# Filler matmuls on TensorE at the idle stretches of the projection and chunk phases

A Trainium2 kernel in raw Bass, reviewed for correctness before it was run.

## The reference

~~~python
import math
import jax
import jax.numpy as jnp
from jax import lax
import numpy as np
D_MODEL = 1024
BATCH = 1
SEQ = 2048
DEPTH = 1
DEC_BATCH = 1
DEC_SEQ = 64
PAST_LEN = 512
CHUNK = 64
EPS = 1e-6
GLA_HEADS = 4
GLA_DK = 64
GLA_DV = 128
GLA_KW = GLA_HEADS * GLA_DK
GLA_VW = GLA_HEADS * GLA_DV
GLA_RANK = 16
GLA_TAU = 16.0
POOL_WINDOWS = (2, 4, 8, 16)
POOL_GROUPS = 4
POOL_GW = 128
POOL_W = POOL_GROUPS * POOL_GW
POOL_BUF = 15
GDN_HEADS = 4
GDN_DK = 128
GDN_DV = 128
GDN_KW = GDN_HEADS * GDN_DK
GDN_VW = GDN_HEADS * GDN_DV
CONV_W = 4
GDN_CONV_CH = 2 * GDN_KW + GDN_VW
N_BRANCH = 3
SPLIT_SIZES = (GLA_KW, GLA_KW, GLA_VW, GLA_RANK, GLA_VW,
               POOL_W, POOL_W,
               GDN_CONV_CH, GDN_HEADS, GDN_HEADS, GDN_VW,
               N_BRANCH * D_MODEL)
D_IN = sum(SPLIT_SIZES)
kernel_name = 'hybrid_gla_pool_gdn_stream_step'
def _split_points():
    pts, acc = [], 0
    for s in SPLIT_SIZES[:-1]:
        acc += s
        pts.append(acc)
    return tuple(pts)
def rmsnorm(x, g):
    xf = x.astype(jnp.float32)
    r = xf * lax.rsqrt(jnp.mean(xf * xf, axis=-1, keepdims=True) + EPS)
    return (r * g.astype(jnp.float32)).astype(x.dtype)
def head_rmsnorm(o, g):
    B, H, L, DV = o.shape
    o = o.transpose(0, 2, 1, 3)
    r = o * lax.rsqrt(jnp.mean(o * o, axis=-1, keepdims=True) + EPS)
    return (r * g.astype(jnp.float32).reshape(H, DV)).reshape(B, L, H * DV)
def to_heads(a, n):
    B, L, W = a.shape
    return a.reshape(B, L, n, W // n).transpose(0, 2, 1, 3)
def l2norm(a):
    return a * lax.rsqrt(jnp.sum(a * a, axis=-1, keepdims=True) + EPS)
def gla_recurrence(q, k, v, logf, s0):
    B, H, L, DK = q.shape
    DV = v.shape[-1]
    C = min(CHUNK, L)
    n = L // C
    def to_chunks(a):
        return a.reshape(B, H, n, C, a.shape[-1]).transpose(2, 0, 1, 3, 4)
    xs = (to_chunks(q), to_chunks(k), to_chunks(v), to_chunks(logf))
    mask = jnp.tril(jnp.ones((C, C), bool))[:, :, None]
    def step(s, inp):
        qc, kc, vc, fc = inp
        b = jnp.cumsum(fc, axis=2)
        diff = b[:, :, :, None, :] - b[:, :, None, :, :]
        decay = jnp.exp(jnp.where(mask, diff, -jnp.inf))
        att = jnp.einsum('bhid,bhjd,bhijd->bhij', qc, kc, decay)
        o = (jnp.einsum('bhij,bhjv->bhiv', att, vc)
             + jnp.einsum('bhid,bhdv->bhiv', qc * jnp.exp(b), s))
        b_last = b[:, :, -1:, :]
        s = (jnp.exp(b_last[:, :, 0, :])[..., None] * s
             + jnp.einsum('bhjd,bhjv->bhdv', kc * jnp.exp(b_last - b), vc))
        return s, o
    s, o = lax.scan(step, s0, xs)
    o = o.transpose(1, 2, 0, 3, 4).reshape(B, H, L, DV)
    return o, s
def gdn_recurrence(q, k, v, g, beta, s0):
    B, H, L, DK = q.shape
    DV = v.shape[-1]
    C = min(CHUNK, L)
    n = L // C
    q, k, v = (a.reshape(B, H, n, C, a.shape[-1]) for a in (q, k, v))
    g = g.reshape(B, H, n, C)
    beta = beta.reshape(B, H, n, C)
    G = jnp.cumsum(g, axis=-1)
    gdiff = G[..., :, None] - G[..., None, :]
    incl = jnp.tril(jnp.ones((C, C), bool))
    strict = jnp.tril(jnp.ones((C, C), bool), -1)
    dec_incl = jnp.exp(jnp.where(incl, gdiff, -jnp.inf))
    dec_strict = jnp.where(strict, dec_incl, 0.0)
    m = beta[..., :, None] * jnp.einsum('bhnid,bhnjd->bhnij', k, k) * dec_strict
    rhs = jnp.concatenate([beta[..., None] * v, (beta * jnp.exp(G))[..., None] * k], axis=-1)
    sol = lax.linalg.triangular_solve(m + jnp.eye(C, dtype=m.dtype), rhs,
                                      left_side=True, lower=True, unit_diagonal=True)
    u_bar, w = sol[..., :DV], sol[..., DV:]
    a_qk = jnp.einsum('bhnid,bhnjd->bhnij', q, k) * dec_incl
    q_dec = q * jnp.exp(G)[..., None]
    k_dec = k * jnp.exp(G[..., -1:] - G)[..., None]
    g_last = jnp.exp(G[..., -1])
    xs = tuple(jnp.moveaxis(a, 2, 0) for a in (u_bar, w, a_qk, q_dec, k_dec, g_last))
    def step(s, inp):
        ub, wc, ac, qd, kd, gl = inp
        u = ub - jnp.einsum('bhcd,bhdv->bhcv', wc, s)
        o = jnp.einsum('bhcd,bhdv->bhcv', qd, s) + jnp.einsum('bhij,bhjv->bhiv', ac, u)
        s = gl[..., None, None] * s + jnp.einsum('bhcd,bhcv->bhdv', kd, u)
        return s, o
    s, o = lax.scan(step, s0, xs)
    o = jnp.moveaxis(o, 0, 2).reshape(B, H, L, DV)
    return o, s
def short_conv(u, buf, w):
    L = u.shape[1]
    ext = jnp.concatenate([buf.astype(u.dtype), u], axis=1)
    y = ext[:, 0:L] * w[0]
    for i in range(1, CONV_W):
        y = y + ext[:, i:i + L] * w[i]
    return jax.nn.silu(y), ext[:, -(CONV_W - 1):]
def pool_mix(u, buf, offset, pool_w, pool_scale):
    B, L, _ = u.shape
    ext = jnp.concatenate([buf.astype(u.dtype), u], axis=1)
    cs = jnp.cumsum(ext.astype(jnp.float32), axis=1)
    cs = jnp.concatenate([jnp.zeros((B, 1, POOL_W), jnp.float32), cs], axis=1)
    end = cs[:, POOL_BUF + 1:POOL_BUF + 1 + L]
    pos = offset + jnp.arange(L)
    means = []
    for gi, win in enumerate(POOL_WINDOWS):
        sl = slice(gi * POOL_GW, (gi + 1) * POOL_GW)
        start = cs[:, POOL_BUF + 1 - win:POOL_BUF + 1 - win + L, sl]
        cnt = jnp.minimum(pos + 1, win).astype(jnp.float32)[None, :, None]
        means.append((end[..., sl] - start) / cnt)
    d = jnp.concatenate(means, axis=-1) - u.astype(jnp.float32)
    d = d.reshape(B, L, POOL_GROUPS, POOL_GW).astype(u.dtype)
    y = jnp.einsum('blgc,gcd->blgd', d, pool_w).reshape(B, L, POOL_W)
    return y * pool_scale, ext[:, -POOL_BUF:]
def layer(x, s_gla, s_gdn, conv_buf, pool_buf, offset,
          norm_pre, w_in, gla_wf2, gla_bf, gla_norm, gla_wo,
          pool_w, pool_scale, pool_wo,
          gdn_conv, gdn_a_log, gdn_dt_bias, gdn_norm, gdn_wo,
          w_out, norm_post):
    f32 = jnp.float32
    B, L, _ = x.shape
    h = rmsnorm(x, norm_pre)
    proj = jnp.einsum('bld,de->ble', h, w_in)
    (gla_q, gla_k, gla_v, gla_f, gla_z, pool_u, pool_z,
     gdn_qkv, gdn_a, gdn_b, gdn_z, gates) = jnp.split(proj, _split_points(), axis=-1)
    q = to_heads(gla_q, GLA_HEADS).astype(f32) * (GLA_DK ** -0.5)
    k = to_heads(gla_k, GLA_HEADS).astype(f32)
    v = to_heads(gla_v, GLA_HEADS).astype(f32)
    logf = jax.nn.log_sigmoid((gla_f @ gla_wf2 + gla_bf).astype(f32)) / GLA_TAU
    logf = to_heads(logf, GLA_HEADS)
    o, s_gla_new = gla_recurrence(q, k, v, logf, s_gla.astype(f32))
    o = head_rmsnorm(o, gla_norm) * jax.nn.silu(gla_z.astype(f32))
    y_gla = o.astype(x.dtype) @ gla_wo
    pooled, pool_buf_new = pool_mix(pool_u, pool_buf, offset, pool_w, pool_scale)
    y_pool = (pooled * jax.nn.silu(pool_z)) @ pool_wo
    qkv, conv_buf_new = short_conv(gdn_qkv, conv_buf, gdn_conv)
    cq, ck, cv = jnp.split(qkv, (GDN_KW, 2 * GDN_KW), axis=-1)
    q = l2norm(to_heads(cq, GDN_HEADS).astype(f32)) * (GDN_DK ** -0.5)
    k = l2norm(to_heads(ck, GDN_HEADS).astype(f32))
    v = to_heads(cv, GDN_HEADS).astype(f32)
    g = -jnp.exp(gdn_a_log.astype(f32)) * jax.nn.softplus(gdn_a.astype(f32) + gdn_dt_bias.astype(f32))
    beta = jax.nn.sigmoid(gdn_b.astype(f32))
    o, s_gdn_new = gdn_recurrence(q, k, v, g.transpose(0, 2, 1), beta.transpose(0, 2, 1),
                                  s_gdn.astype(f32))
    o = head_rmsnorm(o, gdn_norm) * jax.nn.silu(gdn_z.astype(f32))
    y_gdn = o.astype(x.dtype) @ gdn_wo
    gts = jax.nn.sigmoid(gates.astype(f32)).reshape(B, L, N_BRANCH, D_MODEL)
    merged = gts[:, :, 0] * y_gla + gts[:, :, 1] * y_pool + gts[:, :, 2] * y_gdn
    y = merged.astype(x.dtype) @ w_out
    x = x + rmsnorm(y, norm_post)
    return (x, s_gla_new.astype(x.dtype), s_gdn_new.astype(x.dtype),
            conv_buf_new.astype(x.dtype), pool_buf_new.astype(x.dtype))
def setup_inputs(seed: int = 0) -> dict:
    key = jax.random.key(seed)
    ks = jax.random.split(key, 24)
    f32 = jnp.float32
    def nrm(k, shape, scale):
        return jax.random.normal(k, shape, f32) * scale
    dt = jnp.exp(jax.random.uniform(ks[21], (DEPTH, GDN_HEADS), f32, math.log(1e-3), math.log(1e-1)))
    return {
        'x_prompt': nrm(ks[0], (BATCH, SEQ, D_MODEL), 1.0),
        'x_sample': nrm(ks[1], (DEC_BATCH, DEC_SEQ, D_MODEL), 1.0),
        'state_gla': nrm(ks[2], (DEPTH, DEC_BATCH, GLA_HEADS, GLA_DK, GLA_DV), 0.3),
        'state_gdn': nrm(ks[3], (DEPTH, DEC_BATCH, GDN_HEADS, GDN_DK, GDN_DV), 0.1),
        'cache_gdn_conv': nrm(ks[4], (DEPTH, DEC_BATCH, CONV_W - 1, GDN_CONV_CH), 1.0),
        'cache_pool': nrm(ks[5], (DEPTH, DEC_BATCH, POOL_BUF, POOL_W), 1.0),
        'norm_pre': 1.0 + nrm(ks[6], (DEPTH, D_MODEL), 0.05),
        'w_in': nrm(ks[7], (DEPTH, D_MODEL, D_IN), D_MODEL ** -0.5),
        'gla_wf2': nrm(ks[8], (DEPTH, GLA_RANK, GLA_KW), GLA_RANK ** -0.5),
        'gla_bf': nrm(ks[9], (DEPTH, GLA_KW), 0.1),
        'gla_norm': 1.0 + nrm(ks[10], (DEPTH, GLA_VW), 0.05),
        'gla_wo': nrm(ks[11], (DEPTH, GLA_VW, D_MODEL), GLA_VW ** -0.5),
        'pool_w': nrm(ks[12], (DEPTH, POOL_GROUPS, POOL_GW, POOL_GW), POOL_GW ** -0.5),
        'pool_scale': 1.0 + nrm(ks[13], (DEPTH, POOL_W), 0.1),
        'pool_wo': nrm(ks[14], (DEPTH, POOL_W, D_MODEL), POOL_W ** -0.5),
        'gdn_conv': nrm(ks[15], (DEPTH, CONV_W, GDN_CONV_CH), CONV_W ** -0.5),
        'gdn_a_log': jnp.log(jax.random.uniform(ks[16], (DEPTH, GDN_HEADS), f32, 1.0, 16.0)),
        'gdn_dt_bias': dt + jnp.log(-jnp.expm1(-dt)),
        'gdn_norm': 1.0 + nrm(ks[17], (DEPTH, GDN_VW), 0.05),
        'gdn_wo': nrm(ks[18], (DEPTH, GDN_VW, D_MODEL), GDN_VW ** -0.5),
        'w_out': nrm(ks[19], (DEPTH, D_MODEL, D_MODEL), D_MODEL ** -0.5),
        'norm_post': 1.0 + nrm(ks[20], (DEPTH, D_MODEL), 0.05),
    }
def reference(x_prompt, x_sample, state_gla, state_gdn, cache_gdn_conv, cache_pool,
              norm_pre, w_in, gla_wf2, gla_bf, gla_norm, gla_wo,
              pool_w, pool_scale, pool_wo,
              gdn_conv, gdn_a_log, gdn_dt_bias, gdn_norm, gdn_wo,
              w_out, norm_post):
    dtp = x_prompt.dtype
    bp = x_prompt.shape[0]
    yp, ys = x_prompt, x_sample
    p_gla, p_gdn, p_conv, p_pool = [], [], [], []
    s_gla, s_gdn, s_conv, s_pool = [], [], [], []
    for i in range(DEPTH):
        lp = (norm_pre[i], w_in[i], gla_wf2[i], gla_bf[i], gla_norm[i], gla_wo[i],
              pool_w[i], pool_scale[i], pool_wo[i],
              gdn_conv[i], gdn_a_log[i], gdn_dt_bias[i], gdn_norm[i], gdn_wo[i],
              w_out[i], norm_post[i])
        yp, a, b, c, d = layer(yp,
                               jnp.zeros((bp, GLA_HEADS, GLA_DK, GLA_DV), dtp),
                               jnp.zeros((bp, GDN_HEADS, GDN_DK, GDN_DV), dtp),
                               jnp.zeros((bp, CONV_W - 1, GDN_CONV_CH), dtp),
                               jnp.zeros((bp, POOL_BUF, POOL_W), dtp),
                               0, *lp)
        p_gla.append(a); p_gdn.append(b); p_conv.append(c); p_pool.append(d)
        ys, a, b, c, d = layer(ys, state_gla[i], state_gdn[i], cache_gdn_conv[i], cache_pool[i],
                               PAST_LEN, *lp)
        s_gla.append(a); s_gdn.append(b); s_conv.append(c); s_pool.append(d)
    return (yp, ys,
            jnp.stack(p_gla), jnp.stack(p_gdn), jnp.stack(p_conv), jnp.stack(p_pool),
            jnp.stack(s_gla), jnp.stack(s_gdn), jnp.stack(s_conv), jnp.stack(s_pool))
_drawn_inputs = setup_inputs
def setup_inputs(seed=0):
    import zlib
    import numpy as np
    out = dict(_drawn_inputs(seed))
    spreads = {}
    factors = {}
    for name, (base, spread) in spreads.items():
        noise = np.random.default_rng([zlib.crc32(name.encode()), seed]).standard_normal(out[name].shape)
        drawn = base * np.exp(spread * noise) if base else spread * noise
        out[name] = jnp.asarray(drawn.astype(out[name].dtype))
    for name, factor in factors.items():
        out[name] = (out[name] * factor).astype(out[name].dtype)
    return out
~~~

## The kernel before

This version passed the check below.

Parts that the change does not touch are left out, as marked.

~~~python
from contextlib import ExitStack
import concourse.bass as bass
from concourse import mybir
F32 = mybir.dt.float32
F32R = mybir.dt.float32r
ALU = mybir.AluOpType
ACT = mybir.ActivationFunctionType
P = 128
DM = 1024
KD = DM // P
NP_ = 2048
NS_ = 64
NT = NP_ + NS_
TILES = 6
TW = NT // TILES
HEADS = 4
CHUNKS = NP_ // P
BT = 352
TILES_B = NT // BT
EPS = 1e-6
LEVELS = 7
ROW = NT + 2 * 15
POOL_HALO = 15
CONV_HALO = 3
C_IDENT = 0
C_ONES = C_IDENT + P
C_CNT = C_ONES + P
C_END = C_CNT + 16
M_UPPER = 0
HALF = P // 2
M_PAIR = M_UPPER + P
M_SAME = M_PAIR + HALF
M_TOKEN = M_SAME + HALF
M_PAIRS = M_TOKEN + 2
M_END = M_PAIRS + LEVELS * HALF
F_SPECIAL = 0
F_COPY = 1
F_SILU = F_COPY + 8
F_POOL = F_SILU + 8
F_CONV = F_POOL + 8
F_GATE = F_CONV + 12
F_END = F_GATE + 24
LATE_GATES = CHUNKS
HALF_TOKENS = NT // 2
EARLY_GATES = 24 - LATE_GATES
F_LATE = F_GATE + EARLY_GATES
A_SPECIAL = 0
A_COPY = 1
A_POOL = A_COPY + 8
A_CONV = A_POOL + 4
A_GATE = A_CONV + 12
R_GLA_Q, R_GLA_K, R_GLA_V = 0, 2, 4
R_LOGF = 8
R_GB = 10
R_GLA_Z = 11
R_GDN_Z = 15
R_GDN_Q, R_GDN_K, R_GDN_V = 19, 23, 27
R_END = 31
S_NEGA, S_DT, S_BF, S_PSCALE, S_ZNORM, S_CONV, S_EPS, S_QS = 0, 1, 2, 4, 8, 16, 64, 65
S_END = 66
AT_F, AT_G, AT_B, AT_PAIR = 0, 32, 64, 96
# ... lines 62 to 80 left out
def halves_packed(x, s):
    return x.rearrange("p h (m t) -> p h m t", t=s)
def column(tensor, n):
    return tensor[:, n:n + 1] if isinstance(n, int) else tensor[:, bass.ds(n, 1)]
class ChunkInputs:
    ROWS = R_END - R_GLA_K
    STORES = (EARLY_GATES // 2 + 1, EARLY_GATES // 2)
    def __init__(self, nc, context, held):
        words = 2 * self.ROWS * P + 2 * HEADS * P
        self.bytes = context.enter_context(nc.sbuf_tensor("rows_then_inputs", [P, words], F32))
        self.inputs = self.at(0, 2 * self.ROWS * P).rearrange("p (s r t) -> p s r t", s=2, t=P)
        self.q_pad = self.at(2 * self.ROWS * P, words).rearrange("p (s h t) -> p s h t", s=2, t=P)
        self.landed = [held.add(nc.alloc_semaphore(f"in_landed{p}")) for p in range(2)]
        self.logf_landed = [held.add(nc.alloc_semaphore(f"logf_landed{p}")) for p in range(2)]
        self.pad_set = held.add(nc.alloc_semaphore("pad_set"))
        self.gate_stored = [held.add(nc.alloc_semaphore(f"gate_stored{p}")) for p in range(2)]
    def rows_stored(self, eng):
        for p, count in enumerate(self.STORES):
            eng.wait_ge(self.gate_stored[p], count * 16)
    def at(self, a, b):
        return self.bytes[:, a:b]
# ... lines 102 to 111 left out
class BlockWeights:
    def __init__(self, nc, context, held):
        def sb(name, shape, dt=F32):
            return context.enter_context(nc.sbuf_tensor(name, shape, dt))
# ... lines 116 to 119 left out
        self.zero_set = held.add(nc.alloc_semaphore("zero_set"))
        self.landed = [held.add(nc.alloc_semaphore(f"w_landed{p}")) for p in range(2)]
        self.high_ready = held.add(nc.alloc_semaphore("w_high"))
        self.split_ready = held.add(nc.alloc_semaphore("w_split"))
# ... lines 124 to 134 left out
PROJ_TILES = 5
MIDDLE = PROJ_TILES // 2
PROJ_W = 416
MIDDLE_PART = HALF_TOKENS - MIDDLE * PROJ_W
SIG_W = 2 * MIDDLE_PART
# ... lines 140 to 144 left out
class Halves:
    SIZE = KD * HALF_TOKENS
# ... lines 147 to 151 left out
    def tile(self, k, t):
        if t == MIDDLE:
            at = self.starts[0] + k * HALF_TOKENS + MIDDLE * PROJ_W
            step = self.starts[1] - self.starts[0] - MIDDLE * PROJ_W
            return bass.AP(self.words[:, :].tensor, at, [[self.row, P], [step, 2], [1, MIDDLE_PART]])
        half, start = (0, t * PROJ_W) if t < MIDDLE else (1, MIDDLE_PART + (t - MIDDLE - 1) * PROJ_W)
        return self.halves[half][:, k, start:start + PROJ_W]
# ... lines 159 to 169 left out
def opening_schedule():
    STEPS = 6
# ... lines 172 to 179 left out
def project_phase(nc, d, hi, lo, consts, weights, first):
    with ExitStack() as ctx, Held(nc) as held:
        def sb(name, shape, dt=F32):
            return ctx.enter_context(nc.sbuf_tensor(name, shape, dt))
        def sem(name):
            return held.add(nc.alloc_semaphore(name))
        w_hi, w_lo = weights.hi, weights.lo
        rows = [0, 2 * ROW, 3 * ROW, 3 * ROW + 2 * SIG_W, 3 * ROW + 2 * SIG_W + 4 * P]
        X = first.at(rows[0], rows[1]).rearrange("p (s t) -> p s t", s=2)
        T = first.at(rows[1], rows[2])
# ... lines 190 to 192 left out
        Y = sb("row_y", [P, 2, ROW])
        IN = 4
# ... lines 195 to 201 left out
        turned = ctx.enter_context(nc.psum_tensor("turned", [P, 2, KD, P], F32))
# ... lines 203 to 208 left out
        dense = ctx.enter_context(nc.psum_tensor("dense", [P, 2, 512], F32))
        side = ctx.enter_context(nc.psum_tensor("side", [P, 2, 512], F32))
        square_bank = side[:, :, :].rearrange("p a b -> p (a b)")
        ones = consts[:, C_ONES:C_ONES + P]
        ident = consts[:, C_IDENT:C_IDENT + P]
        consts_landed = sem("consts_landed")
        gain_landed = sem("gain_landed")
# ... lines 216 to 232 left out
        side_free = sem("side_free")
        norm_free = sem("norm_free")
        act_done = sem("act_done")
        dve_done = sem("dve_done")
# ... lines 237 to 259 left out
        PARAMS = 12 * 16
        with nc.Block() as block:
            @block.gpsimd
            def _(pool):
# ... lines 264 to 275 left out
                weights.split(nc, pool, F_LATE // 2, F_LATE - 1, 0)
            @block.tensor
            def _(pe):
                def project(f, p, own, before, ahead_of_tile=None):
                    pe.wait_ge(w_split, f + 1)
                    for t in range(PROJ_TILES):
# ... lines 282 to 288 left out
                        for k in range(KD):
                            nc.tensor.matmul(out, w_hi[:, p, k], hi.tile(k, t), start=(k == 0), stop=False)
                            nc.tensor.matmul(out, w_hi[:, p, k], lo.tile(k, t), start=False, stop=False)
                            mm = nc.tensor.matmul(out, w_lo[:, p, k], hi.tile(k, t), start=False,
# ... lines 293 to 298 left out
                def forget_gates(b):
                    for t in range(PROJ_TILES):
                        n = b * PROJ_TILES + t
                        at_least(pe, side_free, n - 1)
                        nc.tensor.matmul(side[:, n % 2, 0:width(t)], wf2[:, b * P:(b + 1) * P],
                                         X[0:16, 0, span(t)], start=True, stop=True) \
                            .then_inc(side_ready, 1)
                def turn(j):
# ... lines 307 to 310 left out
                    for k in range(KD):
                        mm = nc.tensor.transpose(turned[:, j % 2, k, 0:n], x_scaled[j % 2][0:n, k * P:(k + 1) * P],
                                                 ident[0:n, 0:n])
                    mm.then_inc(turned_ready, 1)
                def opening_product(t, f, k):
                    if k == 0:
                        if f == 0:
                            pe.wait_ge(lo_ready, -(-span(t).stop // P))
                        if t == 0:
                            pe.wait_ge(w_split, f + 1)
                        else:
                            pe.wait_ge(act_free, 2 * t + f - 1)
                    out = dense[:, f, 0:width(t)]
                    nc.tensor.matmul(out, w_hi[:, f, k], hi.tile(k, t), start=(k == 0), stop=False)
                    nc.tensor.matmul(out, w_hi[:, f, k], lo.tile(k, t), start=False, stop=False)
                    mm = nc.tensor.matmul(out, w_lo[:, f, k], hi.tile(k, t), start=False, stop=(k == KD - 1))
                    if k == KD - 1:
                        mm.then_inc(dense_ready, 1)
                pe.wait_ge(consts_landed, 16)
                for j in range(norm_tiles):
                    turn(j)
                    for step in plan[j]:
                        opening_product(*step)
                for step in rest:
                    opening_product(*step)
                project(F_COPY + 1, 0, by_act(A_COPY + 1), by_act(A_COPY))
                project(F_COPY + 2, 1, by_act(A_COPY + 2), by_act(A_COPY + 1))
                pe.wait_ge(special_ready, 1)
                forget_gates(0)
                project(F_COPY + 3, 0, by_act(A_COPY + 3), by_act(A_COPY + 2))
                forget_gates(1)
                with pe.Fori(2, 4) as i:
                    for u in range(2):
                        project(i * 2 + (F_COPY + u), 1 - u, by_act(i * 2 + (A_COPY + u)),
                                by_act(i * 2 + (A_COPY + u - 1)))
                project(F_SILU, 1, by_dve(0), by_act(A_COPY + 7))
                project(F_SILU + 1, 0, by_dve(1), by_dve(0))
                with pe.Fori(1, 4) as i:
                    for u in range(2):
                        project(i * 2 + (F_SILU + u), 1 - u, by_dve(i * 2 + u), by_dve(i * 2 + (u - 1)))
                def pool_map(g):
                    pe.wait_ge(pool_d_ready, g + 1)
                    for t in range(PROJ_TILES):
                        n = (2 + g) * PROJ_TILES + t
                        pe.wait_ge(side_free, n - 1)
                        nc.tensor.matmul(side[:, n % 2, 0:width(t)], pool_w[:, g], X[:, 1, span(t)],
                                         start=True, stop=True).then_inc(side_ready, 1)
                for g in range(4):
                    project(F_POOL + 2 * g, 1, by_act(A_POOL + g), by_dve(7 + g))
# ... lines 360 to 363 left out
                def square_sums(j, odd):
                    def two(tile):
# ... lines 366 to 369 left out
                        for t in range(2 * tile, min(2 * tile + 2, PROJ_TILES)):
                            if isinstance(j, int) and j == 0 and t < 2:
                                pe.wait_ge(side_free, 6 * PROJ_TILES + t - 1)
                            else:
                                pe.wait_ge(norm_free, j * PROJ_TILES + (t - 1))
                            nc.tensor.matmul(side[:, (t + odd) % 2, 0:width(t)], ones, T[:, span(t)],
                                             start=True, stop=True).then_inc(side_ready, 1)
                    return two
                def conv_project(j, p, sums=None):
# ... lines 379 to 385 left out
                    conv_project(i * 2 + 3, 0, square_sums(i * 2 + 1, 1))
                conv_project(8, 1, square_sums(6, 0))
                conv_project(9, 0, square_sums(7, 1))
                with pe.Fori(0, EARLY_GATES // 2) as i:
                    conv_project(i * 2 + 10, 1)
                    conv_project(i * 2 + 11, 0)
                for n in range(6):
                    u, t = n // 3, n % 3
                    if t == 0:
                        pe.wait_ge(w_split, F_LATE - 1 + u)
                    pe.wait_ge(act_free, (A_GATE + EARLY_GATES - 2) * PROJ_TILES + n - 1)
                    out = dense[:, (n + 1) % 2, 0:TW]
                    for k in range(KD):
                        cols = slice(t * TW, (t + 1) * TW)
                        nc.tensor.matmul(out, w_hi[:, 1 - u, k], hi[1][:, k, cols], start=(k == 0), stop=False)
                        nc.tensor.matmul(out, w_hi[:, 1 - u, k], lo[1][:, k, cols], start=False, stop=False)
                        mm = nc.tensor.matmul(out, w_lo[:, 1 - u, k], hi[1][:, k, cols], start=False, stop=(k == KD - 1))
                    mm.then_inc(dense_ready, 1)
            @block.scalar
            def _(act):
                def tiles(f, p, write):
                    for t in range(PROJ_TILES):
                        act.wait_ge(dense_ready, f * PROJ_TILES + (t + 1))
                        write(t, dense[:, (t + p) % 2, 0:width(t)])
                def statistics(t):
                    u, n = t % 2, norm_width(t)
                    act.wait_ge(x_landed[t % IN], (t // IN + 1) * 16)
                    nc.scalar.activation(square_bank[0:n, :], x_in[t % IN][0:n], ACT.Square,
                                         accum_out=sums[0:n, u:u + 1]).then_inc(sums_ready, 1)
                    act.wait_ge(sums_ready, t + 1)
                    nc.scalar.activation(logs[:, u:u + 1], sums[:, u:u + 1], ACT.Ln, bias=eps[:, 0:1],
                                         scale=1.0 / DM).then_inc(logs_ready, 1)
                    act.wait_ge(logs_ready, t + 1)
                    nc.scalar.activation(rstd[:, u:u + 1], logs[:, u:u + 1], ACT.Exp,
                                         scale=-0.5).then_inc(rstd_ready, 1)
                def high(t):
                    act.wait_ge(turned_ready, t + 1)
# ... lines 423 to 522 left out
                def norm_logs(j, t, odd):
                    act.wait_ge(side_ready, j * PROJ_TILES + (6 * PROJ_TILES + t + 1))
                    nc.scalar.activation(T[:, span(t)], side[:, (t + odd) % 2, 0:width(t)], ACT.Ln,
                                         bias=small[:, S_EPS:S_EPS + 1]).then_inc(norm_free, 1)
                def norm_exp(j, q_scale):
                    act.wait_ge(norm_free, j * PROJ_TILES + PROJ_TILES)
                    if q_scale:
                        nc.scalar.activation(T[:, 0:NT], T[:, 0:NT], ACT.Exp, scale=-0.5,
                                             bias=small[:, S_QS:S_QS + 1]).then_inc(norm_ready, 1)
                    else:
                        nc.scalar.activation(T[:, 0:NT], T[:, 0:NT], ACT.Exp,
                                             scale=-0.5).then_inc(norm_ready, 1)
                def conv_slot(j, p, normed=None, square=True):
                    write = conv_block(p)
                    if normed is not None:
# ... lines 538 to 556 left out
                with act.Fori(0, 2) as i:
                    conv_slot(i * 2 + 2, 1, True)
                    conv_slot(i * 2 + 3, 0, True)
                conv_slot(6, 1, False)
                conv_slot(7, 0, False)
# ... lines 562 to 589 left out
            def _(dve):
# ... lines 591 to 677 left out
                def windows(g):
                    win = 2 << g
                    span = NT + 2 * POOL_HALO
                    U = X[:, 0]
# ... lines 682 to 697 left out
                    D = X[:, 1]
# ... lines 699 to 728 left out
                SLOT_LINKS = 4
# ... lines 730 to 790 left out
            def _(sp):
# ... lines 792 to 820 left out
                def load_next(f, p):
                    sp.wait_ge(w_split, f + 1)
                    weights.load(sp, d, f + 2, p)
                def store(dst, row, ready, count, stored):
                    sp.wait_ge(ready, count)
                    sp.dma_start(dst, row).then_inc(stored, 16)
                load_next(0, 0)
# ... lines 828 to 895 left out
def chunk_phase(nc, d, consts, h_hi, h_lo, late, early_split, weights, first):
    TURNS = LEVELS - 2
    LEVEL_GROUPS = (range(0, 4), range(4, LEVELS))
    with ExitStack() as ctx, Held(nc) as held:
        def sb(name, shape, dt=F32):
            return ctx.enter_context(nc.sbuf_tensor(name, shape, dt))
        def bank(name, shape=(P, HEADS, P)):
            return ctx.enter_context(nc.psum_tensor(name, list(shape), F32))
# ... lines 904 to 915 left out
        M = sb("M", [P, HEADS, P])
# ... lines 917 to 919 left out
        X = sb("X", [P, HEADS, HALF])
        XT = sb("XT", [P, HEADS, P])
        Z = sb("Z", [P, 2, HEADS, HALF])
# ... lines 923 to 926 left out
        U = sb("U", [P, HEADS, P])
        f_last = sb("f_last", [P, 2, 2])
        F = sb("F", [P, LEVELS + 2, 2, P])
        KF = sb("KF", [P, LEVELS + 1, 2, P])
        q_state = sb("q_state", [P, HEADS, P])
        QF = sb("QF", [P, LEVELS, HEADS, HALF])
# ... lines 933 to 953 left out
        PE_ = ("gbt", "vt", "kt", "KK", "QK", "vtg", "diag", "R", "kdtg", "Og", "U", "O", "dS",
               "dSg", "OT", "OgT")
        DVE_ = ("gb_taken", "kt_taken", "KK_taken", "QK_taken", "XT_ready", "R_taken", "U0_ready",
                "O_scaled", "Og_scaled", "dS_taken", "dSg_taken", "b_ready", "F_diffs", "KF_ready",
                "X_ready", "dcol_diff", "diag_taken", "out_ready", "outg_ready")
        ACT_ = ("vt_taken", "e_row_ready", "d_col_ready", "dec_diff", "dec_ready",
                "vtg_taken", "kdtg_taken", "U_taken", "F_ready", "O_squared", "Og_squared", "O_logs",
                "Og_logs", "rs_ready", "rsg_ready")
        POOL_ = ("pair_upper", "pair_lower", "pair_w_ready", "att_masked", "k_dec_ready", "q_dec_ready", "QF_ready", "gla_att_ready")
        EARLY = {"dSg_taken", "dSg", "dS_taken", "O", "Og", "out_ready", "outg_ready", "R_taken", "KK_taken",
                 "kt_taken", "QF_ready", "KF_ready", "q_dec_ready", "k_dec_ready", "att_masked", "kdtg"}
        S = {n: held.add(nc.alloc_semaphore(n)) for n in PE_ + DVE_ + ACT_ + POOL_}
        z_ready = held.add(nc.alloc_semaphore("z_ready"))
        z_taken = held.add(nc.alloc_semaphore("z_taken"))
        xt_products = held.add(nc.alloc_semaphore("xt_products"))
        xt_updated = held.add(nc.alloc_semaphore("xt_updated"))
        x_turned = held.add(nc.alloc_semaphore("x_turned"))
        x_taken = held.add(nc.alloc_semaphore("x_taken"))
        pairs_ready = held.add(nc.alloc_semaphore("pairs_ready"))
        pairs_masked = held.add(nc.alloc_semaphore("pairs_masked"))
        att_added = held.add(nc.alloc_semaphore("att_added"))
        h_landed = [held.add(nc.alloc_semaphore(f"h_landed{t}")) for t in range(3)]
        h_good = [held.add(nc.alloc_semaphore(f"h_good{t}")) for t in range(3)]
# ... lines 977 to 979 left out
        gate_ready = held.add(nc.alloc_semaphore("gate_ready"))
        gate_taken = held.add(nc.alloc_semaphore("gate_taken"))
        gate_stored = [held.add(nc.alloc_semaphore(f"late_gate_stored{p}")) for p in range(2)]
        row_landed = [held.add(nc.alloc_semaphore(f"row_landed{p}")) for p in range(2)]
        masks_landed = held.add(nc.alloc_semaphore("masks_landed"))
        eps_ready = held.add(nc.alloc_semaphore("eps_ready"))
        state_landed = held.add(nc.alloc_semaphore("state_landed"))
        state_zero = held.add(nc.alloc_semaphore("state_zero"))
# ... lines 988 to 1004 left out
        with nc.Block() as block:
            @block.sync
            def _(sp):
# ... lines 1008 to 1024 left out
                def gate_traffic(c, half, next_half, swap=False):
# ... lines 1026 to 1028 left out
                    for T in range(TILES):
# ... lines 1030 to 1032 left out
                        if swap and r == 1:
                            sp.wait_ge(gate_ready, c * TILES + (T + 1))
                            load_h(t)
                        sp.wait_ge(gate_taken, c * TILES + (T + 3))
                        sp.dma_start(gates[:, bass.ds(c * 2 + (EARLY_GATES - 2 + r - half * LATE_GATES), 1),
                                           half * HALF_TOKENS + t * TW:half * HALF_TOKENS + (t + 1) * TW]
# ... lines 1039 to 1096 left out
                for q in range(2):
                    sp.wait_ge(gate_stored[q], 16 * ((CHUNKS // 2 + 1) * TILES // 2 + 1))
                late.load_in_chunk_phase(sp, d)
                store_states(CHUNKS, "new_gdn_prompt", "new_gla_prompt")
                store(CHUNKS, CHUNKS - 1)
                for q in range(2):
                    sp.wait_ge(gate_stored[q], 16 * ((CHUNKS + 1) * TILES // 2 + 1))
            SAMPLE, FIRST, SECOND = (0, 0, 0, NS_), (1, 0, 1, P), (2, 1, 0, P)
            LAST = (CHUNKS, CHUNKS // 2, 0, P)
# ... lines 1106 to 1113 left out
            def _(pe):
                matmul, transpose = nc.tensor.matmul, nc.tensor.transpose
                def decay_turn(c, i, p, n):
                    pe.wait_ge(in_landed[p], i * 64 + 64)
                    transpose(ring[0][0:n, 2], inputs[:, p, R_GB - R_GLA_K, 0:n], ident).then_inc(S["gbt"], 1)
                GATE_STEPS = TILES * 3 * KD
                TURN_LEVEL, OPENING_STEPS = 3, 22
                def parts(this, then):
                    c, i, p, n = this
                    I = inputs[:, p]
                    L = levels_of(n)
                    sample = n == NS_
                    steps = [0]
                    def gate_products(count):
                        count *= 3
                        for g in range(steps[0], min(steps[0] + count, GATE_STEPS)):
# ... lines 1130 to 1133 left out
                            if k == 0 and part == 0:
                                pe.wait_ge(gate_taken, c * TILES + (T + 1))
                                pe.wait_ge(h_good[t], c + 1)
                            w = gate_w_lo if part == 2 else gate_w_hi
                            h = h_lo if part == 1 else h_hi
                            mm = matmul(gate_bank[:, T % 2, 0:TW], w[:, slot(r), k], h[:, k, t * TW:(t + 1) * TW],
                                        start=(k == 0 and part == 0), stop=(k == KD - 1 and part == 2))
                            if k == KD - 1 and part == 2:
                                mm.then_inc(gate_ready, 1)
                        steps[0] = min(steps[0] + count, GATE_STEPS)
                    def state_read():
                        now(pe, "QK_taken", c)
# ... lines 1146 to 1151 left out
                        for h in range(HEADS):
                            mm = matmul(ring[2][0:n, h], k_dec[:, h, 0:n], state[:, h], start=True, stop=True)
                        mm.then_inc(S["R"], 1)
                    def pairs(g):
# ... lines 1156 to 1160 left out
                        for l in range(levels.start, min(levels.stop, L)):
                            mm = matmul(pair_bank[0:n, l - levels.start, 0:n].rearrange("p (h t) -> p h t", h=2),
                                        KF[:, l, b, 0:n], QF[:, l, 2 * b:2 * b + 2, 0:n // 2],
                                        start=True, stop=True)
                        mm.then_inc(pairs_ready, 1)
                    def diagonal():
                        now(pe, "vtg_taken", c)
                        for b in range(2):
                            mm = matmul(ring[0][0:n, 2 * b:2 * b + 2, 0:n], I[:, b, 0:n],
                                        q_pad[:, p, 2 * b:2 * b + 2, 0:n], start=True, stop=True)
                        mm.then_inc(S["diag"], 1)
                    def key_turns():
                        for b in range(2):
                            mm = transpose(ring[0][0:n, b], KF[:, LEVELS, b, 0:n], ident)
                        mm.then_inc(S["kdtg"], 1)
                    between = {1: diagonal, 2: lambda: pairs(0), 3: lambda: pairs(1), 4: lambda: pairs(2),
                               5: lambda: pairs(3), 6: key_turns}
                    def levels(which):
                        for l in which:
# ... lines 1180 to 1185 left out
                            for h in range(HEADS):
                                cols = slice(0, HALF) if s == HALF else own_quarter
                                mm = matmul(halves_packed(z_bank[0:HALF, h:h + 1, 0:n // 2], s)[:, 0], M[0:n, h, cols],
                                            second_halves(XT[0:n, h:h + 1, 0:n], s)[:, 0], start=True, stop=True)
                            mm.then_inc(z_ready, 1)
                            if l > 1:
                                for h in range(HEADS):
                                    mm = transpose(x_bank[0:n, h, 0:n], XT[0:n, h, 0:n], ident[0:n, 0:n])
                                mm.then_inc(x_turned, 1)
                            between[l]()
# ... lines 1196 to 1209 left out
                            for h in range(HEADS):
                                mm = matmul(halves_packed(xt_bank[0:HALF, h:h + 1, 0:n // 2], s)[:, 0], X[0:n, h],
                                            halves_packed(Z[0:n, s // HALF, h:h + 1, 0:n // 2], s)[:, 0],
                                            start=True, stop=True)
                            mm.then_inc(xt_products, 1)
                    def opening():
                        gate_products(4)
                        before(pe, "dSg_taken", c)
                        for h in range(HEADS):
                            k = I[:, R_GDN_K - R_GLA_K + h, 0:n]
                            mm = matmul(ring[2][0:n, h, 0:n], k, k, start=True, stop=True)
                        mm.then_inc(S["KK"], 1)
                        gate_products(2)
                        before(pe, "out_ready", c)
                        now(pe, "gb_taken", c)
                        for h in range(HEADS):
                            mm = transpose(ring[0][0:n, h], I[:, R_GDN_K - R_GLA_K + h, 0:n], ident)
                        mm.then_inc(S["kt"], 1)
                        before(pe, "outg_ready", c)
                        for h in range(HEADS):
                            mm = transpose(ring[1][0:n, h], I[:, R_GDN_V - R_GLA_K + h, 0:n], ident)
                        mm.then_inc(S["vt"], 1)
                        gate_products(4)
                        now(pe, "KK_taken", c)
                        for h in range(HEADS):
                            mm = matmul(ring[2][0:n, h, 0:n], I[:, R_GDN_K - R_GLA_K + h, 0:n],
                                        I[:, R_GDN_Q - R_GLA_K + h, 0:n], start=True, stop=True)
                        mm.then_inc(S["QK"], 1)
                        gate_products(4)
                        now(pe, "kt_taken", c)
                        for h in range(HEADS):
                            mm = transpose(ring[0][0:n, h], I[:, R_GLA_V - R_GLA_K + h, 0:n], ident)
                        mm.then_inc(S["vtg"], 1)
                        levels(range(1, TURN_LEVEL))
                    def closing():
# ... lines 1245 to 1254 left out
                        for h in range(HEADS):
                            mm = matmul(ring[2][0:n, h], XT[0:n, h, 0:n], U[0:n, h], start=True, stop=True)
                        mm.then_inc(S["U"], 1)
                        gate_products(1)
# ... lines 1259 to 1262 left out
                        for h in range(HEADS):
                            matmul(ring[1][0:n, h], gla_att[0:n, h, 0:n], gla_v[0:n, h], start=True, stop=False)
                            mm = matmul(ring[1][0:n, h], q_state[:, h, 0:n], gla_state[:, h], start=False, stop=True)
                        mm.then_inc(S["Og"], 1)
                        gate_products(1)
# ... lines 1268 to 1272 left out
                        for h in range(HEADS):
                            matmul(ring[0][0:n, h], att[0:n, h, 0:n], U[0:n, h], start=True, stop=False)
                            mm = matmul(ring[0][0:n, h], q_dec[:, h, 0:n], state[:, h], start=False, stop=True)
                        mm.then_inc(S["O"], 1)
                        for h in range(HEADS):
                            mm = matmul(ring[2][:, h], gla_k[0:n, h // 2], gla_v[0:n, h], start=True, stop=True)
                        mm.then_inc(S["dSg"], 1)
                        gate_products(2)
                        now(pe, "Og_scaled", c)
                        now(pe, "Og_squared", c)
                        for h in range(HEADS):
                            mm = matmul(ring[1][:, h], k_tok[0:n, h], U[0:n, h], start=True, stop=True)
                        mm.then_inc(S["dS"], 1)
                        gate_products(2)
                        now(pe, "O_scaled", c)
                        now(pe, "O_squared", c)
                        for h in range(HEADS):
                            mm = transpose(ring[0][:, h, 0:n], sq[0][0:n, h], ident[0:n, 0:n])
                        mm.then_inc(S["OT"], 1)
                        gate_products(2)
                        now(pe, "dS_taken", c)
                        for h in range(HEADS):
                            mm = transpose(ring[1][:, h, 0:n], sq[1][0:n, h], ident[0:n, 0:n])
                        mm.then_inc(S["OgT"], 1)
                        gate_products(2)
# ... lines 1298 to 1304 left out
                decay_turn(*SAMPLE)
                def opening(this, then):
                    parts(this, then)[0]()
                def closing(this, then):
                    parts(this, then)[1]()
                opening(SAMPLE, FIRST)
                closing(SAMPLE, FIRST)
                opening(FIRST, SECOND)
                with pe.Fori(0, CHUNKS // 2 - 1) as i:
                    one, two = (i * 2 + 1, i, 1, P), (i * 2 + 2, i + 1, 0, P)
                    three, four = (i * 2 + 3, i + 1, 1, P), (i * 2 + 4, i + 2, 0, P)
                    closing(one, two)
                    opening(two, three)
                    closing(two, three)
                    opening(three, four)
                closing((CHUNKS - 1, CHUNKS // 2 - 1, 1, P), LAST)
                opening(LAST, None)
                closing(LAST, None)
            @block.scalar
            def _(act):
                copy, activation = nc.scalar.copy, nc.scalar.activation
                def head_norm(c, n, which, name, done):
                    now(act, name, c)
                    for h in range(HEADS):
                        last = activation(sq[which][0:n, h], ring[which][0:n, h], ACT.Square,
                                          accum_out=sums[0:n, which, h:h + 1])
                    last.then_inc(S[name + "_squared"], 1)
                    now(act, name + "_squared", c)
                    activation(logs[0:n, which], sums[0:n, which], ACT.Ln, bias=eps[0:n, 0:1], scale=1.0 / P) \
                        .then_inc(S[name + "_logs"], 1)
                    now(act, name + "_logs", c)
                    activation(rstd[0:n, which], logs[0:n, which], ACT.Exp, scale=-0.5).then_inc(S[done], 1)
                def gates_out(c, t):
                    act.wait_ge(gate_ready, c * TILES + (t + 1))
                    act.wait_ge(gate_stored[t % 2], c * (TILES // 2 * 16) + (t // 2 + 1) * 16)
                    copy(gate_row[:, t % 2], gate_bank[:, t % 2, 0:TW]).then_inc(gate_taken, 1)
                def decay_rows(c, i, p, n):
                    act.wait_ge(row_landed[p], i * 16 + 16)
# ... lines 1343 to 1362 left out
                def chunk(this, then):
                    c, i, p, n = this
                    L = levels_of(n)
# ... lines 1366 to 1404 left out
                    else:
                        before(act, "outg_ready", c)
                        early_split.high(act, nc, late)
                act.sem_inc(gate_taken, 2)
                use_log_exp_tables(nc)
                act.wait_ge(eps_ready, 1)
# ... lines 1411 to 1417 left out
            def _(pool):
# ... lines 1419 to 1453 left out
                def chunk(this, then):
                    c, i, p, n = this
                    I = inputs[:, p]
# ... lines 1457 to 1468 left out
                    if gates:
                        pool.wait_ge(gate_ready, c * TILES + 3)
                        split_gate_w(c + 1, 0)
                    now(pool, "diag_taken", c)
                    pool.wait_ge(pairs_masked, c * HEADS + (HEADS + 1))
                    L = levels_of(n)
# ... lines 1475 to 1486 left out
                    if gates:
                        pool.wait_ge(gate_ready, c * TILES + TILES)
                        split_gate_w(c + 1, 1)
                preload(pool, POOL_)
# ... lines 1491 to 1498 left out
            def _(dve):
# ... lines 1500 to 1546 left out
                def chunk(this, then):
                    c, i, p, n = this
                    I = inputs[:, p]
                    L = levels_of(n)
# ... lines 1551 to 1686 left out
class LateWeights:
    BYTES = 4
    FIRST = 3
    THEN = 4
    def __init__(self, nc, held, offset):
# ... lines 1692 to 1705 left out
        self.wo_landed = [held.add(nc.alloc_semaphore(f"wo_landed{p}")) for p in range(2)]
        self.o_landed = held.add(nc.alloc_semaphore("o_landed"))
        self.first_gates_landed = held.add(nc.alloc_semaphore("first_gates_landed"))
        self.gate_landed = [held.add(nc.alloc_semaphore(f"gate_landed{p}")) for p in range(2)]
        self.first_landed = held.add(nc.alloc_semaphore("w_out_first_landed"))
        self.then_landed = held.add(nc.alloc_semaphore("w_out_then_landed"))
        self.state_stored = held.add(nc.alloc_semaphore("state_stored"))
        self.out_stored = held.add(nc.alloc_semaphore("out_stored"))
        self.outg_stored = held.add(nc.alloc_semaphore("outg_stored"))
# ... lines 1715 to 1734 left out
class EarlySplit:
    K = 12
    BLOCK = 4 * K * P
    PART = 4 * 4 * BT
    def __init__(self, nc, held, weights_at, slot_at):
# ... lines 1740 to 1749 left out
        self.wo_high, self.wo_split = (held.add(nc.alloc_semaphore(n)) for n in ("wo_high", "wo_split"))
        self.o_high, self.o_split = (held.add(nc.alloc_semaphore(n)) for n in ("o_high", "o_split"))
# ... lines 1752 to 1764 left out
def closing_phase(nc, d, late, early):
    K = 12
    LAST = TILES_B - 1
    with ExitStack() as ctx, Held(nc) as held:
        def sem(name):
            return held.add(nc.alloc_semaphore(name))
        def over(name, offset, shape, dt=F32):
            return nc.alloc_sbuf_tensor_at(name, shape, dt, offset=offset)
        BLOCK, PART, ROW = early.BLOCK, early.PART, 4 * DM
# ... lines 1774 to 1800 left out
        y = ctx.enter_context(nc.psum_tensor("y", [P, 2, 3, 512], F32))
        y_tok = ctx.enter_context(nc.psum_tensor("y_tok", [P, DM], F32))
# ... lines 1803 to 2173 left out
def program(nc, d):
    with Held(nc) as held:
        h_offset = (nc.sbuf_base + 31) // 32 * 32
        late = LateWeights(nc, held, h_offset)
        with ExitStack() as ctx:
            def halves(context, names):
                offsets = []
                for name in names:
                    offsets.append((nc.sbuf_base + 31) // 32 * 32)
                    context.enter_context(nc.sbuf_tensor(name, [P, KD, HALF_TOKENS], F32R))
                return offsets
            first_half = halves(ctx, ("h_hi_first", "h_lo_first"))
            consts = ctx.enter_context(nc.sbuf_tensor("constants", [P, C_END], F32))
# ... lines 2187 to 2200 left out
def shape_constants():
# ... lines 2202 to 2210 left out
    for n in range(LEVELS):
        s = 1 << n
        low = (row // (2 * s) == col // (2 * s)) & (row // s % 2 == 1) & (col // s % 2 == 0)
        if n == 0:
            own = (low | low.T).astype(np.float32)
            m[:, M_PAIR:M_PAIR + HALF] = -np.concatenate([own[q, q] for q in (slice(0, HALF), slice(HALF, P))])
            m[:, M_SAME:M_SAME + HALF] = np.tile(np.eye(HALF), (2, 1))
# ... lines 2218 to 2220 left out
def laid_out(x):
# ... lines 2222 to 2247 left out
    return {
# ... lines 2249 to 2254 left out
        "scalars": np.tile(np.array([[EPS, np.log(P ** -0.5)]], np.float32), (P, 1)),
# ... lines 2256 to 2264 left out
_OUTS = {
# ... lines 2266 to 2271 left out
_SCRATCH = {"feat": (P, R_END, NT), "gates": (P, 24, NT), "branch_out": (P, 12, NT), "merged": (P, KD, NT),
            "h_second": (P, 2, KD, HALF_TOKENS)}
def kernel(**inputs):
# ... lines 2275 to 2279 left out
    for name, a in laid_out(inputs).items():
        a = np.ascontiguousarray(a)
        arrays[f"in_{name}"] = a
        d[name] = nc.dram_tensor(f"in_{name}", a.shape, F32, kind="ExternalInput").ap()
    for name, shape in _OUTS.items():
        d[name] = nc.dram_tensor(f"out_{name}", shape, F32, kind="ExternalOutput").ap()
    for name, shape in _SCRATCH.items():
        d[name] = nc.dram_tensor(f"scratch_{name}", shape, F32, kind="Internal").ap()
# ... lines 2288 to 2298 left out
~~~

## The change

The change keeps the matmul array active where TensorE would otherwise wait, so that its clock does not fall back to half rate before the dense work starts. A helper, `keep_busy`, multiplies the identity by itself into a spare PSUM region: before and between the first input turns, and at the end of the projection phase. The chunk phase ends with 18 similar products into `gate_bank`. None of the products is read, so results should stay as they were.

~~~diff
--- before.py
+++ after.py
@@ -325,11 +325,17 @@
                     nc.tensor.matmul(out, w_hi[:, f, k], lo.tile(k, t), start=False, stop=False)
                     mm = nc.tensor.matmul(out, w_lo[:, f, k], hi.tile(k, t), start=False, stop=(k == KD - 1))
                     if k == KD - 1:
                         mm.then_inc(dense_ready, 1)
+                def keep_busy(count):
+                    for _ in range(count):
+                        nc.tensor.matmul(side[:, 0, 0:P], ident, ident, start=True, stop=True)
                 pe.wait_ge(consts_landed, 16)
+                keep_busy(5)
                 for j in range(norm_tiles):
                     turn(j)
+                    if j < 4:
+                        keep_busy((5, 6, 7, 5)[j])
                     for step in plan[j]:
                         opening_product(*step)
                 for step in rest:
                     opening_product(*step)
@@ -400,8 +406,10 @@
                         nc.tensor.matmul(out, w_hi[:, 1 - u, k], hi[1][:, k, cols], start=(k == 0), stop=False)
                         nc.tensor.matmul(out, w_hi[:, 1 - u, k], lo[1][:, k, cols], start=False, stop=False)
                         mm = nc.tensor.matmul(out, w_lo[:, 1 - u, k], hi[1][:, k, cols], start=False, stop=(k == KD - 1))
                     mm.then_inc(dense_ready, 1)
+                pe.wait_ge(norm_free, 8 * PROJ_TILES)
+                keep_busy(4)
             @block.scalar
             def _(act):
                 def tiles(f, p, write):
                     for t in range(PROJ_TILES):
@@ -1319,8 +1327,11 @@
                     opening(three, four)
                 closing((CHUNKS - 1, CHUNKS // 2 - 1, 1, P), LAST)
                 opening(LAST, None)
                 closing(LAST, None)
+                pe.wait_ge(gate_taken, (CHUNKS + 1) * TILES + 2)
+                for _ in range(18):
+                    matmul(gate_bank[:, 0, 0:P], ident, ident, start=True, stop=True)
             @block.scalar
             def _(act):
                 copy, activation = nc.scalar.copy, nc.scalar.activation
                 def head_norm(c, n, which, name, done):
~~~

## The check

The check is the build for the chip, then a run in the instruction-level simulator with its race detector on. The run must end, and the outputs must be finite and agree with the reference within bounds. The ways it can end:

A. it passes
B. a data race: two accesses to the same memory (SBUF, PSUM or DRAM) that nothing orders, a PSUM bank conflict among them
C. a semaphore race: a wait that different increments can meet, or an increment or clear that is not ordered with a wait and can change what the wait sees
D. deadlock or hang: instructions wait on each other for ever, whether the build finds the cycle, the simulator stops, or the run times out
E. NaN or inf turns up in an output or on the way
F. wrong values: finite, but they differ from the reference by more than the check allows
G. a read of memory that was never written or still holds another tile's data, or an access out of bounds
H. the build refuses the kernel: no space, an operand or instruction that the hardware rules do not allow, or a check of the builder such as low-precision accumulation
I. the chip stops the program with an error

## The review, before the run

**Opening fillers and `side` (highest risk).** `keep_busy` writes `side[:, 0, 0:P]`, which is 128 partitions by columns 0–127 of the first `side` bank. That memory has a second name: `square_bank = side[:, :, :].rearrange("p a b -> p (a b)")`. ScalarE uses it in `statistics(t)`: `nc.scalar.activation(square_bank[0:n, :], x_in[t % IN][0:n], ACT.Square, accum_out=...)`. The row is 1024 wide, so each Square covers both `side` banks, including all the columns the filler writes.

What orders the two engines:
- The first `keep_busy(5)` waits only for `consts_landed` reaching 16, a DMA completion.
- `statistics(0)` waits for `x_landed[0]`, another DMA completion. Its result feeds `rstd`, then the scaled input, then `turn(0)`.
- TensorE's first increment here is `turned_ready` inside `turn(0)`. It comes after the fillers in program order and depends on `statistics(0)`. So `statistics(0)` cannot be waiting for the fillers without a deadlock.
- Nothing in view makes the fillers wait for `statistics(0)`. They carry no increment, and the shown wait covers constants only.

This leaves two writes to the same PSUM bytes, from two engines, with no edge between them.

The fillers after `turn(0)` to `turn(3)` (5, 6, 7, 5 of them) have the same trouble. `turn(j)` shows that statistics `j` are done. ScalarE can then run `statistics(j + 1)` or later while TensorE runs its fillers.

The Square's elementwise output is dead; only `accum_out` is used. Numerical damage in the simulator is therefore unlikely, but two conflicting accesses that nothing orders are what a race detector tests for. On the chip, the Trainium skill's PSUM page says two engines in one bank and quadrant at once raise a collision error, even at disjoint columns.

In the old version TensorE first touched `side` in `forget_gates(0)`, after `pe.wait_ge(special_ready, 1)`. That is well after the statistics, so the alias was harmless.

**Fillers against later `side` users.** TensorE writes PSUM in issue order. Later readers wait on `side_ready` from later matmuls, so they cannot see filler data. No count of `side_ready` or `side_free` moves.

**End of the projection phase.** `pe.wait_ge(norm_free, 8 * PROJ_TILES)` waits for 40. `norm_logs` increments `norm_free` once per tile: five tiles for each of eight normed blocks, 40 in all. The wait is reachable. It also proves ScalarE has finished its last read of `side`. Safe.

**End of the chunk phase.** `gate_taken` starts with `act.sem_inc(gate_taken, 2)` and gains one per gate tile. There are 17 chunks (the sample and 16 prompt chunks) with 6 tiles each, so 102 + 2 = 104. The new wait is `(CHUNKS + 1) * TILES + 2` = 104. It is reachable and follows ScalarE's last copy out of `gate_bank`. Safe.

**Shapes and rules.** `ident` is a 128×128 fp32 block in SBUF, and the output is 128 fp32 columns in one bank. `start=True, stop=True` leaves no accumulation open. In the opening the constants have landed. Nothing here reads unwritten memory or should be refused by the build.

**Semaphores and deadlock.** The fillers add no increments. The two new waits have exact final counts, and neither producer depends on a later TensorE instruction. No semaphore race or cycle found.

**Numerics.** Filler results are never consumed. `dense`, `turned` and the opening product groups lie in other banks.

**Least trust:** `keep_busy(5)` before the turn loop, and its repeats for `j < 4`, against `square_bank` in `statistics`.

Chances: A 9%, B 86%, C 1%, D 1%, E 0.5%, F 1%, G 0.5%, H 0.5%, I 0.5%.

Forecast: B

## The result

The version failed with a data race.

~~~text
PsumBankConflict: PSUM bank conflict (core 0): PE WRITE(side) and the earlier Activation WRITE(side) both use PSUM bank 6, partitions 0-31, and nothing orders them: the earlier instruction is Activation instruction #1 and engine PE is only synchronized with Activation instructions through #0. Two engines may not access one 2048-byte PSUM bank within the same 32-partition quadrant at the same time, reads included and whether or not their bytes overlap (here partitions 0-127 on Activation and 0-127 on PE): the bank is one single-ported RAM per partition and the hardware does not arbitrate. On trn2 the NEFF runs to completion and NRT reports TRAINIUM_NC_ERROR_TYPE_PSUM_COLLISION (NRT_EXEC_COMPLETED_WITH_ERR, code 1004), a colliding read can return corrupted data and a colliding Activation or DVE write is mostly dropped; measured for every pairing of a PE write, an Activation read or write and a DVE read or write in one block, clean across quadrants and across banks. Order the two with a semaphore wait, or put them on different banks. (neuron-cc's scheduler fences such pairs, in a pass concourse does not run; Tile serializes the accesses to each PSUM bank.)
Prior Instruction I-4465 : ACT Activation wait:S[x_landed0]>=16 out=[dt.float32@side_set:[[1024, 128], [1, 1024]], dt.float32@sums_set:[[2, 128], [1, 1]]] in=[dt.float32@rows_then_inputs_set+2142:[[8448, 128], [1, 1024]], 0, 1, 0] func=ActivationFunctionType.Square  update:S[sums_ready]++1
Current Instruction I-123 :  PE Matmult wait:S[consts_landed]>=16 out=[dt.float32@side_set:[[1024, 128], [1, 128]]] in=[dt.float32@constants_set:[[272, 128], [1, 128]], dt.float32@constants_set:[[272, 128], [1, 128]]] start_tensor_calc=True stop_tensor_calc=True tile_size=(128, 128) tile_position=(0, 0) 
~~~

## The repair

A later version passed the same check. Against the failing version:

~~~diff
--- before.py
+++ after.py
@@ -320,27 +320,27 @@
                             pe.wait_ge(w_split, f + 1)
                         else:
                             pe.wait_ge(act_free, 2 * t + f - 1)
                     out = dense[:, f, 0:width(t)]
                     nc.tensor.matmul(out, w_hi[:, f, k], hi.tile(k, t), start=(k == 0), stop=False)
                     nc.tensor.matmul(out, w_hi[:, f, k], lo.tile(k, t), start=False, stop=False)
                     mm = nc.tensor.matmul(out, w_lo[:, f, k], hi.tile(k, t), start=False, stop=(k == KD - 1))
                     if k == KD - 1:
                         mm.then_inc(dense_ready, 1)
-                def keep_busy(count):
+                def keep_busy(count, bank):
                     for _ in range(count):
-                        nc.tensor.matmul(side[:, 0, 0:P], ident, ident, start=True, stop=True)
+                        nc.tensor.matmul(bank[:, 1, 0:P], ident, ident, start=True, stop=True)
                 pe.wait_ge(consts_landed, 16)
-                keep_busy(5)
+                keep_busy(5, dense)
                 for j in range(norm_tiles):
                     turn(j)
                     if j < 4:
-                        keep_busy((5, 6, 7, 5)[j])
+                        keep_busy((5, 6, 7, 5)[j], dense)
                     for step in plan[j]:
                         opening_product(*step)
                 for step in rest:
                     opening_product(*step)
                 project(F_COPY + 1, 0, by_act(A_COPY + 1), by_act(A_COPY))
                 project(F_COPY + 2, 1, by_act(A_COPY + 2), by_act(A_COPY + 1))
                 pe.wait_ge(special_ready, 1)
                 forget_gates(0)
                 project(F_COPY + 3, 0, by_act(A_COPY + 3), by_act(A_COPY + 2))
@@ -402,19 +402,19 @@
                     pe.wait_ge(act_free, (A_GATE + EARLY_GATES - 2) * PROJ_TILES + n - 1)
                     out = dense[:, (n + 1) % 2, 0:TW]
                     for k in range(KD):
                         cols = slice(t * TW, (t + 1) * TW)
                         nc.tensor.matmul(out, w_hi[:, 1 - u, k], hi[1][:, k, cols], start=(k == 0), stop=False)
                         nc.tensor.matmul(out, w_hi[:, 1 - u, k], lo[1][:, k, cols], start=False, stop=False)
                         mm = nc.tensor.matmul(out, w_lo[:, 1 - u, k], hi[1][:, k, cols], start=False, stop=(k == KD - 1))
                     mm.then_inc(dense_ready, 1)
                 pe.wait_ge(norm_free, 8 * PROJ_TILES)
-                keep_busy(4)
+                keep_busy(4, side)
             @block.scalar
             def _(act):
                 def tiles(f, p, write):
                     for t in range(PROJ_TILES):
                         act.wait_ge(dense_ready, f * PROJ_TILES + (t + 1))
                         write(t, dense[:, (t + p) % 2, 0:width(t)])
                 def statistics(t):
                     u, n = t % 2, norm_width(t)
                     act.wait_ge(x_landed[t % IN], (t // IN + 1) * 16)
~~~

## Why

**The fault.** The filler's target is a bank that ScalarE uses under another name. The helper writes `nc.tensor.matmul(side[:, 0, 0:P], ident, ident, start=True, stop=True)`. Earlier in the same phase stands `square_bank = side[:, :, :].rearrange("p a b -> p (a b)")`, and `statistics(t)` writes its Square into `square_bank[0:n, :]`. That row is 1024 fp32 wide, so every Square covers both banks of `side`, including columns 0–127 of the first.

**The order of events.** TensorE runs `pe.wait_ge(consts_landed, 16)` and then `keep_busy(5)`. ScalarE's `statistics(0)` waits for `x_landed[0]` to reach `(0 // 4 + 1) * 16 = 16`. These are two separate DMA completions, and neither engine waits for the other.

The tool names exactly this pair. The earlier instruction is the Square that waits on `S[x_landed0]>=16` and writes 1024 columns of `side`. The current one is the Matmult that waits on `S[consts_landed]>=16` and writes 128 columns. The wait on the matmul identifies it as the first filler, and the value 16 on `x_landed0` identifies the Square as tile 0's.

In that run the Square came first, in bank 6, and TensorE was "only synchronized with Activation instructions through #0" while the Square is #1. Nothing in the printed code would make the opposite order safe either. TensorE's fillers increment nothing, and TensorE's first visible increment, in `turn(0)`, comes after them.

Before the change, TensorE first wrote `side` in `forget_gates(0)`. That call follows every `turn(j)` in TensorE's program. By its name, the `x_scaled` turned there is scaled with the results of the Squares (the scaling code is left out), so the scratch use of `side` was over by then. The fillers moved TensorE's first write to `side` ahead of that point.

**The repair.** Three edits remove the fault: the `bank` parameter and the two opening calls that pass `dense`. In this stretch the shown code uses `dense` only for the opening products.

Those products come later on the same engine. The first one waits for `lo_ready` to reach `-(-416 // 128) = 4`, taking tile 0 as 416 wide. That suggests the schedule places no product before `turn(3)`. The last opening fillers come directly after `turn(3)` and before `plan[3]`. So TensorE's own order puts all of them ahead of the first product, and `start=(k == 0)` on the first product with `f` equal to 1, which writes the fillers' bank, discards what they left. In the shown code ScalarE reads `dense` only after `dense_ready`, which the products raise. The schedule itself is left out; that the repaired version passed supports this reading.

This is a cure: the opening fillers no longer write the banks that the Squares write, so no ordering between those two is needed. It does not hide the access from the check.

**Edits that do not matter for this fault.** The index change from 0 to 1 does not free the fillers from the Square, because `square_bank` covers both banks of `side`. `keep_busy(4, side)` at the end stays on `side`; it was already ordered by `pe.wait_ge(norm_free, 8 * PROJ_TILES)`. The chunk-phase fillers on `gate_bank` are unchanged and passed.

**What is not settled.** The run stopped at the first conflict. Whether the fillers after `turn(0)` to `turn(3)` would also be reported against later Squares is not run. Nor is index 0 of `dense`.

## On a chip

Yes, it can do harm on a chip: the Trainium skill's PSUM page says a TensorE write and a ScalarE write in one bank and quadrant at the same time raise a collision error, with the run ending in status 1004 and the ScalarE write mostly dropped. The dropped Square output itself is not read in the shown code; what happens to `accum_out` in a collision is not shown. Whether the two overlap in a given run depends on when the constants and the first input rows land.

## The review in hindsight

The review was right, and it named the pair the tool reported. The deciding step was to look for a second name for the filler's bank: "That memory has a second name", which is `square_bank`. It then compared what each engine waits for, `consts_landed` against `x_landed[0]`, and found no edge.

It closed the opposite direction too, by noting that TensorE's first increment comes after the fillers and depends on `statistics(0)`. It also explained why the older version was safe with the same alias. Its clearing of the two end-of-phase fillers, by counting to 40 and 104, agrees with the repair: both waits stayed as they were and the version passed.

The claim that the fillers after `turn(0)` to `turn(3)` have the same trouble fits the shown code, but the waits in `turn(j)` and part of ScalarE's program are left out, and the run stopped before testing it.

## What to carry to other kernels

A write whose result nobody reads still occupies its PSUM bank, so dummy work needs the same ordering as real work. Before giving an engine an earlier use of a bank, list every tensor in that bank with all its names and views, and every engine that reads or writes one, as scratch or otherwise, in the same stretch. A discarded elementwise output beside an `accum_out` counts as a write. An alias that was safe because one engine arrived late can become a race when that engine starts earlier.
